# A change to a kernel

A Trainium2 kernel in Tile. Each change is traced through the code before it is run; then its result is given, and at the end why.

## The inputs

From the reference program:

~~~python
D_MODEL = 1024
BATCH = 1
SEQ = 512
DEPTH = 1
RET_HEADS = 4
RET_DK = 128
RET_DV = 128
RET_CHUNK = 128
ROPE_BASE = 10000.0
ATT_Q_HEADS = 8
ATT_KV_HEADS = 2
ATT_GROUP = ATT_Q_HEADS // ATT_KV_HEADS
ATT_HEAD_DIM = 64
WINDOW = 128
ATT_BLOCK = 128
NUM_BUCKETS = 32
MAX_DISTANCE = 128
N_EXPERTS = 32
TOP_K = 4
D_FF = D_MODEL
SWIGLU_ALPHA = 1.702
SWIGLU_LIMIT = 7.0
MOE_BLOCK = 128
PLE_DIM = 256
EPS = 1e-5
RET_WIDTH = RET_HEADS * RET_DV
ATT_WIDTH = ATT_Q_HEADS * ATT_HEAD_DIM
MIX_WIDTH = RET_WIDTH + ATT_WIDTH
IN_SIZES = (RET_HEADS * RET_DK, RET_HEADS * RET_DK, RET_HEADS * RET_DV, RET_WIDTH,
            ATT_Q_HEADS * ATT_HEAD_DIM, ATT_KV_HEADS * ATT_HEAD_DIM, ATT_KV_HEADS * ATT_HEAD_DIM)
IN_WIDTH = sum(IN_SIZES)
kernel_name = "hymba_retention_swa_sinks_moe_ple"
_drawn_inputs = setup_inputs
def setup_inputs(seed: int = 0) -> dict:
    key = jax.random.key(seed)
    ks = jax.random.split(key, 24)
    def nrm(k, shape, scale):
        return jax.random.normal(k, shape, jnp.float32) * scale
    return {
        "x": nrm(ks[0], (BATCH, SEQ, D_MODEL), 1.0),
        "p": nrm(ks[1], (DEPTH, BATCH, SEQ, PLE_DIM), 1.0),
        "positions": (jnp.arange(SEQ, dtype=jnp.int32)[None, :]
                      + jax.random.randint(ks[2], (BATCH, 1), 0, 1024, jnp.int32)),
        "rel_bias_table": nrm(ks[3], (NUM_BUCKETS, ATT_Q_HEADS), 0.5),
        "g_mix_norm": 1.0 + nrm(ks[4], (DEPTH, D_MODEL), 0.01),
        "w_in": nrm(ks[5], (DEPTH, D_MODEL, IN_WIDTH), D_MODEL ** -0.5),
        "b_in": nrm(ks[6], (DEPTH, IN_WIDTH), 0.01),
        "ret_norm_g": 1.0 + nrm(ks[7], (DEPTH, RET_HEADS, RET_DV), 0.01),
        "att_sinks": nrm(ks[8], (DEPTH, ATT_Q_HEADS), 0.5),
        "w_out": nrm(ks[9], (DEPTH, MIX_WIDTH, D_MODEL), MIX_WIDTH ** -0.5),
        "g_moe_norm": 1.0 + nrm(ks[10], (DEPTH, D_MODEL), 0.01),
        "w_router": nrm(ks[11], (DEPTH, D_MODEL, N_EXPERTS), D_MODEL ** -0.5),
        "b_router": nrm(ks[12], (DEPTH, N_EXPERTS), 0.01),
        "w_up": nrm(ks[13], (DEPTH, N_EXPERTS, D_MODEL, 2 * D_FF), D_MODEL ** -0.5),
        "b_up": nrm(ks[14], (DEPTH, N_EXPERTS, 2 * D_FF), 0.01),
        "w_down": nrm(ks[15], (DEPTH, N_EXPERTS, D_FF, D_MODEL), D_FF ** -0.5),
        "b_down": nrm(ks[16], (DEPTH, N_EXPERTS, D_MODEL), 0.01),
        "w_ple_gate": nrm(ks[17], (DEPTH, D_MODEL, D_MODEL), D_MODEL ** -0.5),
        "w_ple_proj": nrm(ks[18], (DEPTH, PLE_DIM, D_MODEL), PLE_DIM ** -0.5),
        "g_ple_norm": 1.0 + nrm(ks[19], (DEPTH, D_MODEL), 0.01),
        "g_final": 1.0 + nrm(ks[20], (D_MODEL,), 0.01),
    }
def setup_inputs(seed=0):
    import zlib
    import numpy as np
    out = dict(_drawn_inputs(seed))
    spreads = {}
    factors = {'ret_norm_g': 17.658,
     'att_sinks': 200.0,
     'b_router': 9.798,
     'b_up': 28.083,
     'b_down': 116.868,
     'g_ple_norm': 200.0,
     'g_final': 200.0,
     'g_mix_norm': 3.163,
     'b_in': 3.503,
     'g_moe_norm': 15.839}
    for name, (base, spread) in spreads.items():
        noise = np.random.default_rng([zlib.crc32(name.encode()), seed]).standard_normal(out[name].shape)
        drawn = base * np.exp(spread * noise) if base else spread * noise
        out[name] = __import__('jax').numpy.asarray(drawn.astype(out[name].dtype))
    for name, factor in factors.items():
        out[name] = (out[name] * factor).astype(out[name].dtype)
    return out
~~~

## The kernel

This version passes the check below. Parts that the changes do not touch are left out, as marked.

~~~python
import math
from contextlib import ExitStack, nullcontext
from types import SimpleNamespace
import numpy as np
import concourse.bass as bass
import concourse.tile as tile
from concourse import bass_utils, mybir
from concourse._compat import with_exitstack
F32 = mybir.dt.float32
F32R = mybir.dt.float32r
BF16 = mybir.dt.bfloat16
I32 = mybir.dt.int32
# ... lines 13 to 15 left out
AX = mybir.AxisListType
PSUM = bass.MemoryType.PSUM
DRAM = bass.MemoryType.DRAM
P = 128
S = 512
NT = S // P
D = 1024
KD = D // P
E = 32
FF = 1024
HR = 4
NEG = -1.0e30
EPS = 1e-5
ALPHA = 1.702
LIMIT = 7.0
S_MAX = float(ALPHA * LIMIT / (1.0 + math.exp(-ALPHA * LIMIT)))
CAP = 96
RAW1, RAW2, RAW3 = 3, 5, 4
# ... lines 34 to 40 stand in the diff
CAPS = 64
def _constants():
    c = np.zeros((P, C_N), np.float64)
    r = np.arange(P)
    c[:, C_ID:C_ID + P] = np.eye(P)
    c[:, C_CAUS:C_CAUS + P] = r[:, None] <= r[None, :]
    c[:, C_IOTA:C_IOTA + P] = r[None, :] - FAR
    c[:, C_TRI:C_TRI + P] = r[:, None] < r[None, :]
    for j in range(383):
        dist = 255 - j
        if 0 <= dist < 128:
            if dist < 16:
                b = dist
            else:
                nf = np.float32(dist)
                b = 16 + int(np.float32(np.log(np.float32(nf / np.float32(16)))) / np.float32(math.log(8.0)) * np.float32(16))
                b = min(b, 31)
            c[b, C_REV + j] = 1.0
        else:
            c[32, C_REV + j] = NEG
    half = np.arange(64, dtype=np.float32)
    c[:, C_INV:C_INV + 64] = (np.float64(10000.0) ** (-(half / np.float32(64)).astype(np.float64)))[None, :]
    t = (np.arange(NT)[None, :, None] * P + r[:, None, None] + 1).astype(np.float64)
    g = 1.0 - 2.0 ** (-5.0 - np.arange(HR))
    c[:, C_KS:C_KS + 16] = (g[None, None, :] ** (-t) * 128.0 ** -0.5).reshape(P, 16)
    c[:, C_OS:C_OS + 16] = (g[None, None, :] ** t).reshape(P, 16)
    c[:, C_SGN] = np.where(r % 64 < 32, 1.0, -1.0)
    c[:, C_IO32:C_IO32 + E] = np.arange(E)[None, :]
    c[:, C_SEL:C_SEL + E] = np.tile(np.eye(E), (4, 1))
    for i in range(NT):
        c[:, C_VB + 2 * i] = i * P - 512
# ... lines 72 to 84 stand in the diff
                 att_sinks, w_out, g_moe_norm, w_router, b_router, w_up, b_up, w_down, b_down,
                 w_ple_gate, w_ple_proj, g_ple_norm, g_final, consts, out):
    nc = tc.nc
    x, p = x[0], p[0, 0]
    w_in, w_out, w_router = w_in[0], w_out[0], w_router[0]
    w_up, w_down, b_up, b_down = w_up[0], w_down[0], b_up[0], b_down[0]
    w_ple_gate, w_ple_proj = w_ple_gate[0], w_ple_proj[0]
    x_v = x.rearrange("(i p) d -> p i d", p=P)
    dram = ctx.enter_context(tc.tile_pool(name="dram", bufs=1, space=DRAM))
# ... lines 94 to 99 stand in the diff
        kw = {}
        if space is not None:
            kw["space"] = space
        if side is not None:
            kw["side"] = side
        return stack.enter_context(tc.tile_pool(name=name, bufs=bufs, reuse_waits="tile", **kw))
    const = pool(ctx, "const")
    rawp = pool(ctx, "rawp", RAW1)
    whp = pool(ctx, "whp", 3)
    wlp = pool(ctx, "wlp", 3)
    small = pool(ctx, "small", 3)
    cst = const.tile([P, C_REV], F32, name="cst")
    nc.scalar.dma_start(out=cst[:, 0:P], in_=consts[:, 0:P])
    ident = cst[:, C_ID:C_ID + P]
    R = SimpleNamespace(eid={})
# ... lines 115 to 118 left out
    def split(raw, parts=None, dst=None):
# ... lines 120 to 126 left out
        for src, to in parts:
            R.split_act = nc.scalar.activation(to(wh), src(raw), AF.Copy)
            R.split_dve = nc.vector.tensor_tensor(out=to(wl), in0=src(raw), in1=to(wh).bitcast(F32), op=ALU.subtract)
# ... lines 130 to 136 left out
        nc.sync.dma_start(out=t.rearrange("p (k c) -> p k c", k=8),
                          in_=w_in[:, 2560:2816].rearrange("(k p) c -> p k c", p=P))
    def w_ret(h, k0):
        def load(t):
            tv = t.rearrange("p (k s c) -> p k s c", k=4, s=4)
            src = w_in[k0 * P:(k0 + 4) * P, :].rearrange("(k p) c -> p k c", p=P)
            for s in range(4):
                c0 = s * 512 + h * P
                nc.sync.dma_start(out=tv[:, :, s, :], in_=src[:, :, c0:c0 + P])
        return load
    def expert_of(w, t):
# ... lines 148 to 154 stand in the diff
            nc.sync.dma_start(out=t, in_=expert_of(w_up, e)[k * P:(k + 1) * P, :])
        return load
    def w_down_piece(e, f):
        def load(t):
            nc.sync.dma_start(out=t.rearrange("p (k c) -> p k c", k=2),
                              in_=expert_of(w_down, e)[f * 2 * P:(f + 1) * 2 * P, :].rearrange("(k p) c -> p k c", p=P))
        return load
    def w_proj_piece(t):
        nc.sync.dma_start(out=t.rearrange("p (k c) -> p k c", k=2),
                          in_=w_ple_proj.rearrange("(k p) c -> p k c", p=P))
# ... lines 165 to 181 left out
    def prefetch(after=None):
        if free and state["next"] < min(len(pieces), state["limit"]):
            t, pl_ = raw_tile()
            if after is not None:
                nc.scalar.activation(t[:, 0:1], after[:, 0:1], AF.Copy)
# ... lines 187 to 201 left out
    def bcast(pl_, src, n, name, eng=None, bufs=1):
        t = pl_.tile([P, n], F32, name=name, bufs=bufs)
        (eng or nc.gpsimd).dma_start(out=t, in_=src.rearrange("(o n) -> o n", o=1).broadcast_to([P, n]))
        return t
    def rstd(ss, n, width, mul=None, table=False):
        v = small.tile([P, width], F32, name=f"rs_v{width}")
        y = small.tile([P, width], F32, name=f"rs_y{width}")
        t = small.tile([P, width], F32, name=f"rs_t{width}")
# ... lines 210 to 216 left out
        else:
            nc.vector.tensor_scalar(y.bitcast(I32), v.bitcast(I32), -0.5, float(0x5f3759df), op0=ALU.mult, op1=ALU.add)
# ... lines 219 to 227 left out
        if not table:
            vyy()
            w = small.tile([P, width], F32, name=f"rs_w{width}")
# ... lines 231 to 236 left out
    def sumsq(src, junk):
        ss = small.tile([P, 1], F32, name="ss")
        nc.scalar.activation(junk, src, AF.Square, accum_out=ss)
        return ss
    def split_ps(t, hi, lo):
        nc.scalar.activation(hi, t, AF.Copy)
        return nc.vector.tensor_tensor(out=lo, in0=t, in1=hi.bitcast(F32), op=ALU.subtract)
    def split_t(tp, src, hi, lo, n=KD):
        for g in range(0, n, 4):
            m = min(4, n - g)
            t = tp.tile([P, 4, P], F32, name="tp")
            for j in range(m):
                nc.tensor.transpose(out=t[:, j, :], in_=src[:, (g + j) * P:(g + j + 1) * P], identity=ident)
            ins = split_ps(t[:, 0:m, :], hi[:, g:g + m, :], lo[:, g:g + m, :])
        return ins
    def mm3(o, lhs, rhs, first, last):
# ... lines 253 to 255 left out
        nc.tensor.matmul(o, lhsT=ah, rhs=bl, start=False, stop=last)
    def mm4(o, lhs, rhs, first, last):
        for a, b in ((0, 0), (1, 0), (0, 1)):
            for k in range(4):
                nc.tensor.matmul(o, lhsT=lhs(k)[a], rhs=rhs(k)[b], start=(first and (a, b, k) == (0, 0, 0)),
                                 stop=(last and (a, b, k) == (0, 1, 3)))
# ... lines 262 to 270 left out
    tp = pool(px, "tpp", 2, PSUM)
# ... lines 272 to 278 left out
    bias_c = const.tile([P, 16], F32, name="bias_c")
    pos_i = const.tile([P, NT], I32, name="pos_i")
# ... lines 281 to 290 left out
    warm = small.tile([P, 1], F32, name="warm", bufs=1)
    nc.vector.memset(warm, 1.0)
    nc.scalar.activation(warm, warm, AF.Sqrt)
    nc.scalar.dma_start(out=cst[:, P:C_REV], in_=consts[:, P:C_REV])
    nc.gpsimd.dma_start(out=pos_i, in_=positions[0].rearrange("(i p) -> p i", p=P))
    sink_b = bcast(const, att_sinks[0], 8, "sink_b")
    for i in range(NT):
# ... lines 298 to 300 left out
        split_t(tp, xn, xh[:, :, i * P:(i + 1) * P], xl[:, :, i * P:(i + 1) * P])
# ... lines 302 to 315 left out
    nc.gpsimd.dma_start(out=rng_b, in_=ret_norm_g.rearrange("o h d -> o (h d)").broadcast_to([P, 512]))
    def side_tables():
        rev_c = at2.tile([P, 512], F32, name="s_sb")[:, 0:384]
        nc.scalar.dma_start(out=rev_c, in_=consts[:, C_REV:C_N])
        tab = at2.tile([P, 512], F32, name="pT")[:, 0:P]
        nc.vector.memset(tab, 0.0)
        nc.vector.memset(tab[32:33, :], 1.0)
        tab8 = small.tile([32, 8, 1], F32, name="tab8", bufs=1)
        nc.gpsimd.dma_start(out=tab8, in_=rel_bias_table.rearrange("b (h o) -> b h o", o=1))
        nc.vector.tensor_copy(out=tab[0:32, :].rearrange("p (h r) -> p h r", r=16), in_=tab8.broadcast_to([32, 8, 16]))
# ... lines 326 to 331 left out
        t = tp.tile([P, 4, P], F32, name="tp")
        nc.tensor.transpose(out=t[:, 0, :], in_=vec, identity=ident)
        nc.vector.tensor_copy(out=bias_c, in_=t[:, 0, 0:16])
        t = tp.tile([P, 4, P], F32, name="tp")
        nc.tensor.matmul(t[:, 0:3, :], lhsT=tab, rhs=rev_c, start=True, stop=True)
        rev = at2.tile([P, 512], F32, name="s_sb")[:, 0:384]
        nc.vector.tensor_copy(out=rev, in_=flat(t[:, 0:3, :]))
        nc.gpsimd.dma_start(out=rev_d, in_=rev.rearrange("p (o j) -> p o j", o=1).broadcast_to([P, 8, 384]))
        nc.gpsimd.dma_start(out=band, in_=bass.AP(tensor=rev_d.tensor, offset=rev_d.offset + 127,
                                                  ap=[[383, P], [P * 384, 8], [1, 256]]))
    def attention_in():
# ... lines 343 to 350 left out
        t = tp.tile([P, 4, P], F32, name="tp")
        for i in range(NT):
            nc.tensor.transpose(out=t[:, i, :], in_=avT[:, i * P:(i + 1) * P], identity=ident)
# ... lines 354 to 366 left out
    def rotary_tables():
        pos_f = small.tile([P, NT], F32, name="pos_f", bufs=1)
        nc.vector.tensor_copy(out=pos_f, in_=pos_i)
        ang = rp.tile([P, 2, 256], F32, name="qkT").rearrange("p a b -> p (a b)")[:, 0:256].rearrange("p (i d) -> p i d", i=NT)
        for i in range(NT):
            nc.vector.tensor_scalar(ang[:, i, :], cst[:, C_INV:C_INV + 64], pos_f[:, i:i + 1], None, op0=ALU.mult)
# ... lines 373 to 377 left out
        for dst, shift in ((sin, 0.0), (cos, 0.25)):
# ... lines 379 to 392 left out
            with tc.issue_after(R.sqrt.ins):
                nc.scalar.activation(dst, red, AF.Sin)
        nc.vector.tensor_scalar(nsin, sin, -1.0, None, op0=ALU.mult)
    def attention(nb):
# ... lines 397 to 399 left out
        for kv in range(2):
            rows = slice(kv * 64, kv * 64 + 64)
            o_ps = oap.tile([P, 4, P], F32, name="o_ps")
            sm = small.tile([P, 4], F32, name="sm")
            mx = small.tile([P, 4], F32, name="mx")
            nmx = small.tile([P, 4], F32, name="nmx")
            for gp in range(2):
                h0 = kv * 4 + gp * 2
                g2 = slice(gp * 2, gp * 2 + 2)
                s_ps = sps.tile([P, 512], F32, name="s_ps").rearrange("p (a b) -> p a b", a=2)
                for g in range(2):
                    nc.tensor.matmul(s_ps[:, g, 0:nk * P], lhsT=aqT[rows, gp * 2 + g, nb * P:(nb + 1) * P],
                                     rhs=akT[rows, k0:k0 + nk * P], start=True, stop=True)
# ... lines 413 to 416 left out
                nc.vector.tensor_reduce(out=mx[:, g2], in_=s_sb[:, :, 0:nk * P], op=ALU.max, axis=AX.X)
                nc.vector.tensor_tensor(out=mx[:, g2], in0=mx[:, g2], in1=sink_b[:, h0:h0 + 2], op=ALU.max)
                nc.vector.tensor_scalar(nmx[:, g2], mx[:, g2], -1.0, None, op0=ALU.mult)
                for g in range(2):
                    c = gp * 2 + g
                    nc.scalar.activation(s_sb[:, g, 0:nk * P], s_sb[:, g, 0:nk * P], AF.Exp, bias=nmx[:, c:c + 1],
                                         accum_out=sm[:, c:c + 1])
                t = tp.tile([P, 4, P], F32, name="tp")
                for g in range(2):
                    for kb in range(nk):
                        nc.tensor.transpose(out=t[:, g * nk + kb, :], in_=s_sb[:, g, kb * P:(kb + 1) * P], identity=ident)
                pT = at2.tile([P, 512], F32, name="pT").rearrange("p (a b) -> p a b", a=4)
                nc.any.tensor_copy(out=pT[:, 0:2 * nk], in_=t[:, 0:2 * nk])
                for g in range(2):
                    for kb in range(nk):
                        nc.tensor.matmul(o_ps[:, gp * 2 + g, 0:64], lhsT=pT[:, g * nk + kb, :],
                                         rhs=av[:, k0 // P + kb, rows], start=(kb == 0), stop=(kb == nk - 1))
            es = small.tile([P, 4], F32, name="es")
            nc.vector.tensor_tensor(out=es, in0=sink_b[:, kv * 4:kv * 4 + 4], in1=mx, op=ALU.subtract)
            nc.scalar.activation(es, es, AF.Exp)
            nc.vector.tensor_tensor(out=es, in0=es, in1=sm, op=ALU.add)
            nc.vector.reciprocal(out=es, in_=es)
            nc.vector.tensor_tensor(
                out=o_sb[:, kv * 256:(kv + 1) * 256].rearrange("p (g d) -> p g d", g=4),
                in0=o_ps[:, :, 0:64], in1=es.rearrange("p (g o) -> p g o", o=1).broadcast_to([P, 4, 64]), op=ALU.mult)
        split_t(tp, o_sb, mix[nb][0][:, 4:8, :], mix[nb][1][:, 4:8, :], n=4)
    caus = cst[:, C_CAUS:C_CAUS + P]
    ks = cst[:, C_KS:C_KS + 16].rearrange("p (i h) -> p i h", h=HR)
    osc = cst[:, C_OS:C_OS + 16].rearrange("p (i h) -> p i h", h=HR)
    b_v = b_in[0:1, 0:2048].rearrange("o (s c) -> o s c", s=4)
    def retention(h):
        bias = rp.tile([P, 4, P], F32, name="bias", bufs=1)
        nc.gpsimd.dma_start(out=bias, in_=b_v[:, :, h * P:(h + 1) * P].broadcast_to([P, 4, P]))
# ... lines 450 to 452 left out
        for grp in range(2):
            i0 = grp * 2
            u = rp.tile([P, 2, 512], F32, name="u")
            for ii in range(2):
                tok = slice((i0 + ii) * P, (i0 + ii + 1) * P)
# ... lines 458 to 466 left out
            i2 = slice(i0, i0 + 2)
            for t_o, t_i, tab_ in ((0, 1, nsin), (1, 0, sin)):
                nc.gpsimd.tensor_tensor(
                    out=rbv[:, :, :, t_o, :], in0=uv[:, :, :, t_i, :],
                    in1=tab_[:, i2].rearrange("p i (o d) -> p i o d", o=1).broadcast_to([P, 2, 2, 64]), op=ALU.mult)
            nc.vector.tensor_tensor(
                out=ra.rearrange("p i (a d) -> p i a d", a=4), in0=u[:, :, 0:256].rearrange("p i (a d) -> p i a d", a=4),
                in1=cos[:, i2].rearrange("p i (o d) -> p i o d", o=1).broadcast_to([P, 2, 4, 64]), op=ALU.mult)
            nc.vector.tensor_tensor(out=ra, in0=ra, in1=rb, op=ALU.add)
            t = tp.tile([P, 4, P], F32, name="tp")
            for a in range(2):
                for ii in range(2):
                    nc.tensor.transpose(out=t[:, a * 2 + ii, :], in_=ra[:, ii, a * P:(a + 1) * P], identity=ident)
            qkT = rp.tile([P, 2, 256], F32, name="qkT")
            nc.scalar.activation(flat(qkT), flat(t), AF.Copy)
            vs = rp.tile([P, 2, P], F32, name="vs")
            nc.gpsimd.tensor_tensor(out=vs, in0=u[:, :, 256:384], in1=ks[:, i2, h:h + 1].broadcast_to([P, 2, P]),
# ... lines 484 to 486 left out
            nc.gpsimd.tensor_tensor(
                out=gt, in0=gt, in1=rng_b[:, h * P:(h + 1) * P].rearrange("p (o d) -> p o d", o=1).broadcast_to([P, 2, P]),
                op=ALU.mult)
            o_ps = orp.tile([P, 4, P], F32, name="or_ps")
            for ii in range(2):
                n = i0 + ii
                cs = slice(ii * P, (ii + 1) * P)
# ... lines 494 to 509 left out
            ss = small.tile([P, 2], F32, name="ss2")
            for ii in range(2):
                junk = rp.tile([P, P], F32, name="junk", bufs=1)
                nc.scalar.activation(junk, o_ps[:, ii, :], AF.Square, scale=osc[:, i0 + ii, h:h + 1],
# ... lines 514 to 516 left out
            nc.vector.tensor_tensor(out=y, in0=o_ps[:, 0:2, :], in1=rs.rearrange("p (i o) -> p i o", o=1).broadcast_to([P, 2, P]),
                                    op=ALU.mult)
            nc.vector.tensor_tensor(out=y, in0=y, in1=gt, op=ALU.mult)
            t = tp.tile([P, 4, P], F32, name="tp")
            for ii in range(2):
                nc.tensor.transpose(out=t[:, ii, :], in_=y[:, ii, :], identity=ident)
# ... lines 523 to 537 left out
    rt = pool(right, "rt", side="right")
# ... lines 539 to 544 left out
    R.bias = rt.tile([P, 1536], F32R, name="bias")
    sv = b_raw[:, 0:1024].rearrange("p (c t) -> p c t", t=2)[:, :, 1]
    nc.gpsimd.tensor_scalar(sv, sv, 1.0, None, op0=ALU.add)
    b_hi = whp.tile([P, 2048], F32R, name="wh")
    nc.scalar.activation(b_hi[:, 0:1536], b_raw[:, 0:1536], AF.Copy)
    for r0 in (0, 64):
        nc.gpsimd.memset(b_raw[r0:r0 + E, 0:1536], 0.0)
    nc.vector.scalar_tensor_tensor(R.bias, in0=b_hi[:, 0:1536].bitcast(F32), scalar=cst[:, C_SGN:C_SGN + 1],
                                   in1=b_raw[:, 0:1536], op0=ALU.mult, op1=ALU.add)
    state["limit"] = n_moe
    while free:
        prefetch()
    free.append(b_pool)
    prefetch()
# ... lines 559 to 569 stand in the diff
    nc.gpsimd.memset(same, 0.0)
    for v in range(2):
        nc.gpsimd.memset(same[v * 64:v * 64 + 64, v * 64:v * 64 + 64], 1.0)
# ... lines 573 to 588 stand in the diff
        eng.tensor_copy(out=v[..., 4], in_=r0)
        eng.tensor_tensor(out=r1, in0=r0, in1=v[..., 4], op=ALU.subtract)
        eng.tensor_copy(out=v[..., 5], in_=r1)
    tl = pool(px, "tl", 2, side="right")
    h1 = tl.tile([P, NT, D], F32, name="h1", bufs=1)
    for i in range(NT):
        nc.gpsimd.dma_start(out=h1[:, i, :], in_=x_v[:, i, :])
    g_moe = xe[1]
    nc.gpsimd.dma_start(out=g_moe, in_=g_moe_norm[0].rearrange("(o n) -> o n", o=1).broadcast_to([P, D]))
    b_rt = bcast(tl, b_router[0], E, "b_rt")
    wr = tl.tile([P, KD, E], F32, name="wr", bufs=1)
    nc.gpsimd.dma_start(out=wr, in_=w_router.rearrange("(k p) e -> p k e", p=P))
# ... lines 601 to 607 stand in the diff
        top_f = small.tile([P, 4], F32, name="top_f")
        nv = small.tile([P, 1], F32, name="nv")
        gk = small.tile([P, 4], F32, name="gk")
        gs = small.tile([P, 1], F32, name="gs")
# ... lines 612 to 618 stand in the diff
        nc.vector.tensor_reduce(out=msk, in_=oh.rearrange("p k e -> p e k"), op=ALU.add, axis=AX.X)
        nc.vector.tensor_copy(out=msk_b[:, i, :], in_=msk)
        nc.gpsimd.tensor_scalar(nv, top_v[:, 0:1], -1.0, None, op0=ALU.mult)
# ... lines 622 to 627 stand in the diff
            nc.tensor.matmul(o, lhsT=ones_b, rhs=msk_b[:, j, :], start=(j == 0), stop=False)
        nc.tensor.matmul(o, lhsT=tri_b, rhs=msk_b[:, i, :], start=(i == 0), stop=True)
        nc.vector.scalar_tensor_tensor(posm[:, i, :], in0=msk, scalar=-FAR, in1=o, op0=ALU.mult, op1=ALU.add)
        nc.vector.tensor_scalar(v_all[:, i, 0:2, 2], o[:, 0:2], -1.0, None, op0=ALU.mult)
        og = tl.tile([P, 4, E], F32, name="og", bufs=1)
        nc.gpsimd.tensor_tensor(out=og, in0=oh, in1=gk.rearrange("p (k o) -> p k o", o=1).broadcast_to([P, 4, E]), op=ALU.mult)
        nc.vector.tensor_reduce(out=gates[:, i, :], in_=og.rearrange("p k e -> p e k"), op=ALU.add, axis=AX.X)
        fill_v(v_all[:, i, 0:2], None, gates[:, i, 0:2], tl.tile([P, 2], F32, name="r0"), tl.tile([P, 2], F32, name="r1"),
               nc.gpsimd)
    lg = tl.tile([P, NT, E], F32, name="lg", bufs=1)
    hs = [[None, None] for _ in range(NT)]
    for c in range(2):
        cs = slice(c * 512, (c + 1) * 512)
        ws = {1: next_piece(), 0: next_piece()}
        for i in range(NT):
            tok = slice(i * P, (i + 1) * P)
# ... lines 644 to 652 left out
            t = tp.tile([P, 4, P], F32, name="tp")
            for j in range(4):
                k = c * 4 + j
                nc.tensor.transpose(out=t[:, j, :], in_=h1[:, i, k * P:(k + 1) * P], identity=ident)
            hs[i][c] = small.tile([P, 1], F32, name="hs", bufs=8)
            ht = tl.tile([P, 4, P], F32, name="hT")
            nc.scalar.activation(flat(ht), h1[:, i, cs], AF.Square, scale=1.0 / 32.0, accum_out=hs[i][c])
            nc.scalar.activation(ht, t, AF.Copy)
# ... lines 661 to 665 left out
            else:
                nc.vector.tensor_tensor(out=lg[:, i, :], in0=o, in1=lg[:, i, :], op=ALU.add)
                xn = tl.tile([P, D], F32, name="xn")
                for cc in range(2):
                    cs = slice(cc * 512, (cc + 1) * 512)
                    nc.gpsimd.tensor_tensor(out=xn[:, cs], in0=h1[:, i, cs], in1=g_moe[:, cs], op=ALU.mult)
                r = rstd(hs[i], None, 1)
                R.last_act = nc.scalar.activation(xn, xn, AF.Copy, scale=r)
                logits = tl.tile([P, E], F32, name="logits")
                nc.vector.scalar_tensor_tensor(logits, in0=lg[:, i, :], scalar=r, in1=b_rt, op0=ALU.mult, op1=ALU.add)
# ... lines 676 to 706 stand in the diff
                                     in_=xg.rearrange("s (h d) -> (s h) d", h=h),
                                     in_offset=bass.IndirectOffsetOnAxis(ap=idx[0:n, :], axis=0),
                                     bounds_check=S * h - 1, oob_is_err=False)
    def prep(src):
        h, l = R.sa.tile([P, KD, P], F32R, name="xTh", bufs=1), R.sa.tile([P, KD, P], F32R, name="xTl", bufs=1)
        R.prep = split_t(R.tp, src, h, l)
        return h, l
    def transposed64(src, dst, scale=1.0):
        t = R.tp.tile([P, 4, P], F32, name="tp")
        for j in range(4):
            nc.tensor.transpose(out=t[:, j, :], in_=src[:, j * P:(j + 1) * P], identity=ident)
        nc.scalar.activation(dst.rearrange("p (v j) s -> p j v s", v=2), t.rearrange("p j (v s) -> p j v s", v=2), AF.Copy,
                             scale=scale)
        return dst
    def prep64(src):
        h = R.sa.tile([P, KD, P], F32R, name="xTh", bufs=1).bitcast(F32)[:, 0:4, :]
        return transposed64(src, h.rearrange("p j (v s) -> p (j v) s", v=2))
    def act_t64(a):
        return transposed64(a, R.sb.tile([P, KD, 64], F32, name="aT64", bufs=1), 1.0 / ALPHA)
    def add_bias(o, e, c0, n, **kw):
# ... lines 727 to 733 stand in the diff
    def up(xT, piece, e):
        h = [up_tile(), up_tile()]
        for k in range(KD):
            wh, wl = piece(k)
            for a, w in ((xT[0], wh), (xT[1], wh), (xT[0], wl)):
                for n in range(4):
                    nc.tensor.matmul(h[n // 2][:, n % 2 * 512:n % 2 * 512 + 512], lhsT=a[:, k, :],
                                     rhs=w[:, n * 512:(n + 1) * 512], start=(k == 0 and a is xT[0] and w is wh), stop=False)
        add_bias(h, e, 0, 1024, start=False, stop=True)
# ... lines 743 to 749 stand in the diff
        n = w.shape[1] // 2
        for c in range(0, n, 512):
            for v in range(2):
                nc.tensor.matmul(o[v * 64:v * 64 + 64, c:c + 512], lhsT=xT[:, k, :], rhs=w[:, v * n + c:v * n + c + 512],
                                 start=False, stop=last, tile_position=(0, v * 64))
    def up64(xT, e):
        h = up_tile()
        bias64(h, e, 0)
        for k in range(KD):
            whole_piece(lambda w: pairs64(h, xT, k, w, k == KD - 1))
# ... lines 760 to 769 left out
    def act(h):
        sg = R.sb.tile([P, FF], F32, name="sg", bufs=1)
        a = R.sb.tile([P, FF], F32, name="a", bufs=1)
        for v, h_ in enumerate(h):
            hv = h_.rearrange("p (c t) -> p c t", t=2)
            cs = slice(v * 512, (v + 1) * 512)
            nc.scalar.activation(sg[:, cs], hv[:, :, 0], AF.Silu, scale=ALPHA)
# ... lines 777 to 782 left out
    def act_t(a, dst=None):
        h, l = dst or [R.sb.tile([P, KD, P], F32R, name=n, bufs=1) for n in ("aTh", "aTl")]
        for g in range(2):
            t = R.tp.tile([P, 4, P], F32, name="tp")
            for j in range(4):
                k = g * 4 + j
                nc.tensor.transpose(out=t[:, j, :], in_=a[:, k * P:(k + 1) * P], identity=ident)
            g4 = slice(g * 4, g * 4 + 4)
            nc.scalar.activation(h[:, g4, :], t, AF.Copy, scale=1.0 / ALPHA)
# ... lines 792 to 805 left out
                                         start=False, stop=(k == KD - 1 and w is wl))
        return o
    def gated(o, gate):
        y = R.sb.tile([P, D], F32, name="y")
        nc.scalar.activation(y[:, 0:o.shape[1]], o, AF.Copy, scale=gate)
        return y
    def scatter(y, idx, n, h=1):
        nc.gpsimd.indirect_dma_start(out=acc.rearrange("s (h d) -> (s h) d", h=h),
                                     out_offset=bass.IndirectOffsetOnAxis(ap=idx[0:n, :], axis=0),
                                     in_=y[0:n, 0:D // h], in_offset=None, bounds_check=S * h - 1, oob_is_err=False,
# ... lines 816 to 826 stand in the diff
        nc.tensor.matmul(o, lhsT=ones_b, rhs=msk_b[:, j, :], start=(j == 0), stop=(j == NT - 1))
    key = tl.tile([P, E], F32, name="key", bufs=1)
    nc.vector.scalar_tensor_tensor(key, in0=o, scalar=float(E), in1=cst[:, C_KEY:C_KEY + E], op0=ALU.mult, op1=ALU.add)
    cmp = tl.tile([P, E], F32, name="cmp", bufs=1)
# ... lines 831 to 850 stand in the diff
    nb_f = tl.tile([P, NT, E], F32, name="nb_f", bufs=1)
    for j in range(NT):
        nc.vector.tensor_scalar(nb_f[:, j, :], more, float(j * P), None, op0=ALU.is_gt)
    nb_s = tl.tile([P, E], F32, name="msk")
    nc.vector.tensor_reduce(out=nb_s, in_=nb_f.rearrange("p j e -> p e j"), op=ALU.add, axis=AX.X)
    nc.vector.tensor_copy(out=nblk, in_=nb_s)
    nb_m = small.tile([P, 1], F32, name="nb_m", bufs=1)
# ... lines 858 to 880 stand in the diff
        R.sb = pool(stack, f"{tag}_sb", 2)
        R.up = pool(stack, f"{tag}_up", 2, PSUM)
        if dn:
            R.dn = pool(stack, f"{tag}_dn", 1, PSUM)
        R.tp = pool(stack, f"{tag}_tp", 2, PSUM)
    mx = ctx.enter_context(ExitStack())
    open_pools(mx, "moe")
    with tc.issue_after(R.last.ins), tc.issue_after(R.last_act.ins):
        ahead = [next_piece() for _ in range(2)]
        with tc.issue_after(R.split_dve.ins):
            xT = prep(xe[0])
        nc.scalar.activation(warm, warm, AF.Silu)
    with tc.issue_after(R.prep.ins):
        ahead.append(next_piece())
    aT = None
    for e in range(E + 1):
        if e < E:
            def piece(k, e=e):
                if ahead:
# ... lines 900 to 912 stand in the diff
        if e == E:
            tmp = raw_tile()
            p_sb = tmp[0][:, 0:D].rearrange("p (i d) -> p i d", i=NT)
            nc.sync.dma_start(out=p_sb, in_=p.rearrange("(i p) d -> p i d", p=P))
            state["limit"] = n_moe + 3
            for _ in range(3):
                prefetch(after=y)
            ph, pl = halves(raw_tile(F32R)[0], 2)
            for i in range(NT):
                split_t(R.tp, p_sb[:, i, :], ph[:, :, i * P:(i + 1) * P], pl[:, :, i * P:(i + 1) * P], n=2)
            aT = aT_last
        if e > 0:
            big = BIG[e - 1]
            y = gated(down(aT, lambda f: next_piece(), e - 1) if big else down64(aT, e - 1), routes[e - 1][1])
            scatter(y, routes[e - 1][0], CAP if big else P, 1 if big else 2)
        if e < E - 1:
            aT = act_t(a) if BIG[e] else act_t64(a)
# ... lines 930 to 933 left out
    def project(ps, js):
        for j in js:
            for c in range(2):
                tok = slice(j * P, (j + 1) * P)
# ... lines 938 to 940 left out
        for j in js:
            nc.scalar.activation(proj[j], ps[:, (j - js[0]) * D:(j - js[0] + 1) * D], AF.Copy)
    project(R.dn.tile([P, D], F32, name="dn"), (0,))
# ... lines 944 to 948 left out
    any_v = nc.values_load(any_blk[0:1, 0:1], min_val=0, max_val=NT)
    with tc.If(any_v > 0), ExitStack() as sx:
        open_pools(sx, "ovf", False)
        ov = pool(sx, "ovf")
        nc.vector.tensor_tensor(out=posm, in0=posm, in1=cap_r.rearrange("p (o e) -> p o e", o=1).broadcast_to([P, NT, E]),
                                op=ALU.subtract)
        for i in range(NT):
            nc.gpsimd.dma_start(out=pos_d.rearrange("e p i -> p e i")[:, :, i], in_=posm[:, i, :])
            nc.gpsimd.dma_start(out=gate_d.rearrange("e p i -> p e i")[:, :, i], in_=gates[:, i, :])
        pe = ov.tile([P, NT], F32, name="pe")
        ge = ov.tile([P, NT], F32, name="ge")
        with tc.For_i(0, E, 1) as ev:
            n_e = nc.values_load(nblk[0:1, bass.ds(ev, 1)], min_val=0, max_val=NT)
            nc.sync.dma_start(out=pe, in_=pos_d[bass.ds(ev, 1), :, :].rearrange("o p i -> p (o i)"))
            nc.sync.dma_start(out=ge, in_=gate_d[bass.ds(ev, 1), :, :].rearrange("o p i -> p (o i)"))
            nc.vector.tensor_scalar(pe, pe, float(P), None, op0=ALU.add)
            with tc.For_i(0, n_e, 1):
                nc.vector.tensor_scalar(pe, pe, -float(P), None, op0=ALU.add)
                v = ov.tile([P, NT, 6], BF16, name="v")
                for c in range(2):
                    nc.vector.tensor_copy(out=v[:, :, c], in_=vb[:, :, c])
                nc.vector.tensor_scalar(v[:, :, 2], pe, -1.0, -FAR, op0=ALU.mult, op1=ALU.add)
                fill_v(v, None, ge, ov.tile([P, NT], F32, name="r0"), ov.tile([P, NT], F32, name="r1"), nc.vector)
                idx, gate = route(pe.rearrange("p (i o) -> p i o", o=1), v)
                xd = R.sb.tile([P, D], F32, name="y")
                nc.gpsimd.memset(xd, 0.0)
                gather(idx, xd, P)
                xTd = prep(xd)
                def product(o, lhs, w, b, plus, c0=0):
                    for n in range(o.shape[1] // 512):
                        os = slice(n * 512, (n + 1) * 512)
                        cs = slice(c0 + n * 512, c0 + (n + 1) * 512)
                        for k in range(KD):
                            t = t_f[:, 0:512]
                            nc.sync.dma_start(out=t, in_=w[bass.ds(ev, 1), k * P:(k + 1) * P, cs].rearrange("o p c -> p (o c)"))
# ... lines 984 to 986 left out
                        nc.sync.dma_start(out=bt, in_=b[bass.ds(ev, 1), cs].broadcast_to([P, 512]))
# ... lines 988 to 997 left out
                scatter(gated(od, gate), idx, P)
    ep2 = pool(ctx, "ep2", 2)
    mm = pool(ctx, "mm_e", 1, PSUM)
    tp = pool(ctx, "tp_e", 2, PSUM)
    for i in range(NT):
        ld = nc.sync.dma_start(out=h2[i], in_=acc[i * P:(i + 1) * P, :])
    with tc.issue_after(ld.ins):
# ... lines 1005 to 1009 left out
    free += [t[1] for t in (last, tmp, tf, tr)]
    hT = {}
    ss1 = {}
    def transposed(i):
        hT[i] = ep2.tile([P, KD, P], F32R, name="hh"), ep2.tile([P, KD, P], F32R, name="hl")
        split_t(tp, h2[i], *hT[i])
    def gate(i, c, parts=1):
        n = 512 // parts
        for j in range(parts):
            cs = slice(c * 512 + j * n, c * 512 + (j + 1) * n)
# ... lines 1020 to 1024 left out
            with tc.issue_after(R.split_act.ins):
                nc.scalar.activation(sig, ps, AF.Sigmoid)
            nc.vector.tensor_tensor(out=proj[i][:, cs], in0=proj[i][:, cs], in1=sig, op=ALU.mult)
            ss = small.tile([P, 1], F32, name="ss_e", bufs=8)
            nc.scalar.activation(sig, proj[i][:, cs], AF.Square, scale=1.0 / 32.0, accum_out=ss)
            nc.gpsimd.tensor_tensor(out=proj[i][:, cs], in0=proj[i][:, cs], in1=g_ple[:, cs], op=ALU.mult)
            ss1.setdefault(i, []).append(ss)
    def finish(i):
# ... lines 1033 to 1038 left out
        for c in range(2):
            cs = slice(c * 512, (c + 1) * 512)
            ss.append(small.tile([P, 1], F32, name="ss_f", bufs=4))
            nc.vector.scalar_tensor_tensor(h2[i][:, cs], in0=proj[i][:, cs], scalar=r, in1=h2[i][:, cs], op0=ALU.mult,
                                           op1=ALU.add)
            nc.scalar.activation(proj[i][:, cs], h2[i][:, cs], AF.Square, scale=1.0 / 32.0, accum_out=ss[c])
            nc.gpsimd.tensor_tensor(out=h2[i][:, cs], in0=h2[i][:, cs], in1=g_fin[:, cs], op=ALU.mult)
        r = rstd(ss, None, 1)
        for c in range(2):
            cs = slice(c * 512, (c + 1) * 512)
            o = ep2.tile([P, 512], F32, name="o", bufs=4)
            if c == 0:
                nc.scalar.activation(o, h2[i][:, cs], AF.Copy, scale=r)
# ... lines 1052 to 1092 left out
~~~

## The check

Each version is built for the chip and then run in the instruction-level simulator with its race detector on. The run must end, and the outputs must be finite and agree with the reference within bounds. A version can fail by a data race, a semaphore race, a deadlock, NaN or inf, wrong values, a read of memory that it has not written, or a refusal by the build. The simulator fills memory that was never written with NaN and refuses most reads of bytes that still belong to an earlier tile. Tile gives a tile its slot at its first write; tiles of one tag take their slots in the order in which the code first writes them, while other ready work may be reordered; a deadlock over slots is found when the kernel is built.

## Change 1, to the kernel above

~~~diff
--- before.py
+++ after.py
@@ -34,7 +34,7 @@
 FAR = 1000.0
 C_ID, C_CAUS, C_IOTA, C_TRI = 0, 128, 256, 384
 C_INV, C_KS, C_OS, C_IO32, C_SEL, C_VB, C_BASE = 512, 576, 592, 608, 640, 672, 680
-C_BASE2, C_SGN, C_HALF, C_EID, C_KEY, C_RANK, C_REV, C_N = 688, 696, 697, 698, 704, 736, 768, 1152
+C_SGN, C_HALF, C_EID, C_TOK, C_KEY, C_REV, C_N = 696, 697, 698, 700, 704, 736, 1120
 BIG = [c == "L" for c in "LL" + "SLLSL" * 5 + "SLLLS"]
 NBIG = sum(BIG)
 RANK = [sum(BIG[:t]) if BIG[t] else NBIG + t - sum(BIG[:t]) for t in range(len(BIG))]
@@ -72,13 +72,11 @@
         c[:, C_VB + 2 * i + 1] = r
     c[:, C_BASE] = 512
     c[:, C_BASE + 1] = r
-    c[:, C_BASE2] = 512
-    c[:, C_BASE2 + 1] = r % 64
     c[:, C_HALF] = r // 64
     c[:, C_EID] = (r % E) / 4
     c[:, C_KEY:C_KEY + E] = -np.arange(E)[None, :]
     c[:, C_KEY:C_KEY + 2] += np.array([[65536, 32768]])
-    c[:, C_RANK:C_RANK + E] = np.array(RANK)[None, :]
+    c[:, C_TOK:C_TOK + NT] = np.arange(NT)[None, :] * P + r[:, None] - 512
     return c.astype(np.float32)
 @with_exitstack
 def hymba_kernel(ctx, tc, x, p, positions, rel_bias_table, g_mix_norm, w_in, b_in, ret_norm_g,
@@ -94,6 +92,7 @@
     acc = dram.tile([S, D], F32, name="acc")
     xg = dram.tile([S, D], F32, name="xg")
     rev_d = dram.tile([P, 8, 384], F32, name="rev_d")
+    slot_d = [dram.tile([CAP * E, 2], F32, name=f"slot_d{k}") for k in range(4)]
     pos_d = dram.tile([E, P, NT], F32, name="pos_d")
     gate_d = dram.tile([E, P, NT], F32, name="gate_d")
     def pool(stack, name, bufs=1, space=None, side=None):
@@ -148,7 +147,8 @@
         if t < 2:
             return w[t]
         if t not in R.eid:
-            R.eid[t] = nc.values_load(R.eid_i[0:1, t:t + 1], engines=[mybir.EngineType.SP], min_val=0, max_val=E - 1)
+            r = RANK[t]
+            R.eid[t] = nc.values_load(R.eid_i[0:1, r:r + 1], engines=[mybir.EngineType.SP], min_val=0, max_val=E - 1)
         return w[bass.ds(R.eid[t], 1)].rearrange("o k c -> (o k) c")
     def w_up_piece(e, k):
         def load(t):
@@ -559,11 +559,11 @@
     ident_b = const.tile([P, P], BF16, name="ident_b")
     tri_b = const.tile([P, P], BF16, name="tri_b")
     ones_b = const.tile([P, P], BF16, name="ones_b")
-    base_b = const.tile([P, 16], BF16, name="base_b")
+    base_b = const.tile([P, 6], BF16, name="base_b")
     nc.gpsimd.tensor_copy(out=ident_b, in_=ident)
     nc.gpsimd.tensor_copy(out=tri_b, in_=cst[:, C_TRI:C_TRI + P])
     nc.gpsimd.memset(ones_b, 1.0)
-    nc.gpsimd.tensor_copy(out=base_b, in_=cst[:, C_BASE:C_BASE + 16])
+    nc.gpsimd.tensor_copy(out=base_b, in_=cst[:, C_BASE:C_BASE + 6])
     sel = const.tile([P, E], F32R, name="sel")
     nc.scalar.activation(sel[:, 0:2], cst[:, C_SEL:C_SEL + 2], AF.Copy)
     same = const.tile([P, P], F32, name="same")
@@ -573,16 +573,20 @@
     iota = cst[:, C_IOTA:C_IOTA + P]
     io32 = cst[:, C_IO32:C_IO32 + E]
     vb = cst[:, C_VB:C_VB + 8].rearrange("p (i c) -> p i c", c=2)
-    pg = rt.tile([P, NT, 2 * E], F32, name="pg")
-    posm, gates = pg[:, :, 0:E], pg[:, :, E:2 * E]
-    posp = rt.tile([P, NT, E], F32, name="posp")
+    posm = rt.tile([P, NT, E], F32, name="posm")
+    gates = rt.tile([P, NT, E], F32, name="gates")
     cap_r = rt.tile([P, E], F32, name="cap_r")
     R.eid_i = rt.tile([P, E], I32, name="eid_i")
     msk_b = rt.tile([P, NT, E], BF16, name="msk_b")
-    v_all = rt.tile([P, NT, E, 6], BF16, name="v_all")
+    v_all = rt.tile([P, NT, 2, 6], BF16, name="v_all")
+    pay = rt.tile([P, NT, 4, 2], F32, name="pay")
+    slots = rt.tile([P, E, 2], F32, name="slots")
+    slot_i = rt.tile([P, E], I32, name="slot_i")
     nblk = rt.tile([P, E], I32, name="nblk")
     xe = [rt.tile([P, D], F32, name=f"xe{j}") for j in range(2)]
     nc.gpsimd.memset(xe[0], 0.0)
+    for k in range(4):
+        nc.gpsimd.dma_start(out=slot_d[k].rearrange("(s e) c -> s (e c)", e=E), in_=xe[0][0:CAP, 0:2 * E])
     def fill_v(v, pos_neg, gate, r0, r1, eng):
         eng.tensor_copy(out=v[..., 3], in_=gate)
         eng.tensor_tensor(out=r0, in0=gate, in1=v[..., 3], op=ALU.subtract)
@@ -601,7 +605,11 @@
     nc.gpsimd.tensor_tensor(out=wr, in0=wr, in1=bias_c[:, 6:14].rearrange("p (k o) -> p k o", o=1).broadcast_to([P, KD, E]),
                             op=ALU.mult)
     for c in range(2):
-        nc.gpsimd.tensor_copy(out=v_all[:, :, :, c], in_=vb[:, :, c:c + 1].broadcast_to([P, NT, E]))
+        nc.gpsimd.tensor_copy(out=v_all[:, :, :, c], in_=vb[:, :, c:c + 1].broadcast_to([P, NT, 2]))
+    oh_all = tl.tile([P, NT, 4, E], F32, name="oh_all", bufs=1)
+    nc.gpsimd.memset(slots, 0.0)
+    for k in range(4):
+        nc.gpsimd.tensor_copy(out=pay[:, :, k, 0], in_=cst[:, C_TOK:C_TOK + NT])
     def route_tile(i, logits):
         top_v = small.tile([P, 8], F32, name="top_v")
         top_i = small.tile([P, 8], U32, name="top_i")
@@ -612,7 +620,7 @@
         nc.vector.max(out=top_v, in_=logits)
         nc.vector.max_index(out=top_i, in_max=top_v, in_values=logits)
         nc.vector.tensor_copy(out=top_f, in_=top_i[:, 0:4])
-        oh = tl.tile([P, 4, E], F32, name="oh")
+        oh = oh_all[:, i]
         nc.vector.tensor_tensor(out=oh, in0=io32.rearrange("p (o e) -> p o e", o=1).broadcast_to([P, 4, E]),
                                 in1=top_f.rearrange("p (k o) -> p k o", o=1).broadcast_to([P, 4, E]), op=ALU.is_equal)
         msk = tl.tile([P, E], F32, name="msk")
@@ -622,6 +630,7 @@
         nc.scalar.activation(gk, top_v[:, 0:4], AF.Exp, bias=nv, accum_out=gs)
         nc.vector.reciprocal(out=gs, in_=gs)
         nc.vector.tensor_scalar(gk, gk, gs, None, op0=ALU.mult)
+        nc.gpsimd.tensor_copy(out=pay[:, i, :, 1], in_=gk)
         t = tp.tile([P, 4, P], F32, name="tp")
         o = t[:, 0, 0:E]
         for j in range(i):
@@ -676,31 +685,21 @@
                 nc.sync.dma_start(out=xg[tok, :], in_=xn)
                 nc.sync.dma_start(out=acc[tok, :], in_=h1[:, i, :])
                 route_tile(i, logits)
-    def route(posm_ap, v_ap, big=True):
+    def route(posm_ap, v_ap):
         sm = R.sa.tile([P, NT, P], BF16, name="slot_m")
-        if big:
-            nc.vector.tensor_tensor(out=sm, in0=iota.rearrange("p (o s) -> p o s", o=1).broadcast_to([P, NT, P]),
-                                    in1=posm_ap.broadcast_to([P, NT, P]), op=ALU.is_equal)
-        else:
-            nc.vector.tensor_tensor(out=sm.rearrange("p i (u s) -> p i u s", u=2),
-                                    in0=iota[:, 0:64].rearrange("p (o u s) -> p o u s", o=1, u=1).broadcast_to([P, NT, 2, 64]),
-                                    in1=posm_ap.rearrange("p i (o u) -> p i o u", o=1).broadcast_to([P, NT, 2, 64]),
-                                    op=ALU.is_equal)
-        b0 = 0 if big else C_BASE2 - C_BASE
+        nc.vector.tensor_tensor(out=sm, in0=iota.rearrange("p (o s) -> p o s", o=1).broadcast_to([P, NT, P]),
+                                in1=posm_ap.broadcast_to([P, NT, P]), op=ALU.is_equal)
         t = R.tp.tile([P, 4, P], F32, name="tp")
-        idx = small.tile([P, 1], I32, name="idx", bufs=8)
-        ig = small.tile([P, 2], F32, name="ig", bufs=8)
+        idx = small.tile([P, 1], I32, name="idx", bufs=4)
+        ig = small.tile([P, 2], F32, name="ig", bufs=4)
         for c in range(2):
             o = t[:, 0, c * 3:c * 3 + 3]
-            nc.tensor.matmul(o, lhsT=ident_b, rhs=base_b[:, b0 + c * 3:b0 + c * 3 + 3], start=True, stop=False)
+            nc.tensor.matmul(o, lhsT=ident_b, rhs=base_b[:, c * 3:c * 3 + 3], start=True, stop=False)
             for i in range(NT):
                 nc.tensor.matmul(o, lhsT=sm[:, i, :], rhs=v_ap[:, i, c * 3:c * 3 + 3], start=False, stop=(i == NT - 1))
             nc.vector.tensor_reduce(out=ig[:, c:c + 1], in_=o, op=ALU.add, axis=AX.X)
             if c == 0:
-                if big:
-                    R.last = nc.vector.tensor_copy(out=idx, in_=ig[:, 0:1])
-                else:
-                    nc.vector.tensor_scalar(idx, ig[:, 0:1], 2.0, cst[:, C_HALF:C_HALF + 1], op0=ALU.mult, op1=ALU.add)
+                R.last = nc.vector.tensor_copy(out=idx, in_=ig[:, 0:1])
         return idx, ig[:, 1:2]
     def gather(idx, dst, n, h=1):
         return nc.gpsimd.indirect_dma_start(out=dst[0:n, 0:D // h], out_offset=None,
@@ -727,7 +726,7 @@
         for c in range(0, n, 512):
             for v in range(2):
                 rows = slice(v * 64, v * 64 + 64)
-                nc.tensor.matmul(o[v][:, c:c + 512], lhsT=sel[rows, e:e + 1].broadcast_to([64, P]),
+                nc.tensor.matmul(o[v][:, c:c + 512], lhsT=sel[rows, RANK[e]:RANK[e] + 1].broadcast_to([64, P]),
                                  rhs=R.bias[rows, c0 + c:c0 + c + 512], **kw)
     def up_tile():
         return R.up.tile([P, 1024], F32, name="up")
@@ -743,7 +742,7 @@
         return h
     def bias64(o, e, c0):
         s2 = R.sa.tile([P, P], F32R, name="sel2")
-        nc.scalar.activation(s2, same, AF.Copy, scale=sel[:, e:e + 1].bitcast(F32))
+        nc.scalar.activation(s2, same, AF.Copy, scale=sel[:, RANK[e]:RANK[e] + 1].bitcast(F32))
         for c in range(0, o.shape[1], 512):
             nc.tensor.matmul(o[:, c:c + 512], lhsT=s2, rhs=R.bias[:, c0 + c:c0 + c + 512], start=True, stop=False)
     def pairs64(o, xT, k, w, last):
@@ -816,11 +815,15 @@
                                      compute_op=ALU.add)
     R.sa, R.sb, R.tp = tl, tl, tp
     routes = {}
-    def static_route(e):
-        routes[e] = route((posm if e < 2 else posp)[:, :, e:e + 1], v_all[:, :, e, :], BIG[e])
+    def static_gather(e):
+        if e < 2:
+            routes[e] = route(posm[:, :, e:e + 1], v_all[:, :, e, :])
+        else:
+            r = RANK[e]
+            routes[e] = slot_i[:, r:r + 1], slots[:, r, 1:2]
         R.last_pool = gather(routes[e][0], xe[e % 2], CAP if BIG[e] else P, 1 if BIG[e] else 2)
-    static_route(0)
-    static_route(1)
+    static_gather(0)
+    static_gather(1)
     t = tp.tile([P, 4, P], F32, name="tp")
     o = t[:, 0, 0:E]
     for j in range(NT):
@@ -831,20 +834,35 @@
     kc = small.tile([P, 2], F32, name="kc", bufs=1)
     nc.vector.tensor_tensor(out=cmp, in0=key, in1=cst[:, C_SEL:C_SEL + E], op=ALU.mult)
     nc.vector.tensor_reduce(out=kc[:, 0:1], in_=cmp, op=ALU.add, axis=AX.X)
+    lt = tl.tile([P, E], BF16, name="lt", bufs=1)
+    nc.vector.tensor_scalar(lt, key, kc[:, 0:1], None, op0=ALU.is_lt)
+    rank4 = t[:, 2, 0:E]
+    nc.tensor.matmul(rank4, lhsT=ones_b, rhs=lt, start=True, stop=True)
     nc.vector.tensor_scalar(cmp, key, kc[:, 0:1], None, op0=ALU.is_gt)
     nc.vector.tensor_reduce(out=kc[:, 1:2], in_=cmp, op=ALU.add, axis=AX.X)
-    perm = rt.tile([P, 2 * E], F32, name="perm")
-    nc.gpsimd.memset(perm, 0.0)
-    nc.vector.tensor_scalar(perm[:, 0:E], cst[:, C_RANK:C_RANK + E], kc[:, 1:2], None, op0=ALU.is_equal)
+    perm = tl.tile([P, E], F32, name="perm", bufs=1)
+    nc.vector.tensor_scalar(perm, io32, kc[:, 1:2], None, op0=ALU.is_equal)
     u = t[:, 1, 0:E]
-    nc.tensor.matmul(u, lhsT=cst[:, C_EID:C_EID + 1].broadcast_to([P, P]), rhs=perm[:, 0:E], start=True, stop=True)
+    nc.tensor.matmul(u, lhsT=cst[:, C_EID:C_EID + 1].broadcast_to([P, P]), rhs=perm, start=True, stop=True)
+    base_r = tl.tile([P, 1, E], F32, name="base_r", bufs=1)
+    nc.vector.tensor_scalar(base_r[:, 0, :], rank4, 0.25, FAR * E, op0=ALU.mult, op1=ALU.add)
+    val = tl.tile([P, NT, E], F32, name="val", bufs=1)
+    nc.vector.scalar_tensor_tensor(val, in0=posm, scalar=float(E), in1=base_r.broadcast_to([P, NT, E]), op0=ALU.mult,
+                                   op1=ALU.add)
+    nc.vector.tensor_tensor(out=oh_all, in0=oh_all, in1=val.rearrange("p i (k e) -> p i k e", k=1).broadcast_to([P, NT, 4, E]),
+                            op=ALU.mult)
+    dest_f = small.tile([P, NT * 4], F32, name="dest_f", bufs=1)
+    nc.vector.tensor_reduce(out=dest_f, in_=oh_all.rearrange("p i k e -> p (i k) e"), op=ALU.add, axis=AX.X)
+    dest = small.tile([P, NT * 4], I32, name="dest", bufs=1)
+    nc.vector.tensor_copy(out=dest, in_=dest_f)
+    for i in range(NT):
+        for k in range(4):
+            nc.gpsimd.indirect_dma_start(
+                out=slot_d[k], out_offset=bass.IndirectOffsetOnAxis(ap=dest[:, i * 4 + k:i * 4 + k + 1], axis=0),
+                in_=pay[:, i, k, :], in_offset=None, bounds_check=CAP * E - 1, oob_is_err=False)
     nc.vector.tensor_copy(out=R.eid_i, in_=u)
     R.order = nc.scalar.activation(sel[:, 2:E], perm[:, 2:E], AF.Copy)
-    lt = tl.tile([P, E], BF16, name="lt", bufs=1)
-    nc.vector.tensor_scalar(lt, key, kc[:, 0:1], None, op0=ALU.is_lt)
-    u = t[:, 2, 0:E]
-    nc.tensor.matmul(u, lhsT=ones_b, rhs=lt, start=True, stop=True)
-    nc.vector.tensor_scalar(cap_r, u, 4.0 * NBIG - 2.0, None, op0=ALU.is_lt)
+    nc.vector.tensor_scalar(cap_r, rank4, 4.0 * NBIG - 2.0, None, op0=ALU.is_lt)
     nc.vector.tensor_scalar(cap_r, cap_r, float(CAP - CAPS), float(CAPS), op0=ALU.mult, op1=ALU.add)
     more = tl.tile([P, E], F32, name="cmp", bufs=1)
     nc.vector.tensor_tensor(out=more, in0=o, in1=cap_r, op=ALU.subtract)
@@ -858,23 +876,16 @@
     nc.vector.tensor_reduce(out=nb_m, in_=nb_s, op=ALU.max, axis=AX.X)
     any_blk = rt.tile([P, 1], I32, name="any_blk")
     nc.vector.tensor_copy(out=any_blk, in_=nb_m)
-    nc.vector.tensor_copy(out=perm[E:2 * E, E:2 * E], in_=perm[E:2 * E, 0:E])
-    nc.vector.memset(perm[E:2 * E, 0:E], 0.0)
-    t = tp.tile([P, 4, P], F32, name="tp")
-    for i in range(NT):
-        nc.tensor.transpose(out=t[0:2 * E, i, :], in_=pg[:, i, :], identity=ident)
-    pgT = tl.tile([2 * E, NT, P], F32, name="pgT", bufs=1)
-    nc.scalar.activation(pgT, t[0:2 * E], AF.Copy)
-    t = tp.tile([P, 4, P], F32, name="tp")
-    for i in range(NT):
-        nc.tensor.matmul(t[:, i, 0:2 * E], lhsT=pgT[:, i, :], rhs=perm[0:2 * E, :], start=True, stop=True)
-    nc.vector.tensor_copy(out=posp, in_=t[:, :, 0:E])
-    gp = tl.tile([P, NT, E], F32, name="gp", bufs=1)
-    nc.scalar.activation(gp, t[:, :, E:2 * E], AF.Copy)
-    ts_ = slice(2, E)
-    nc.gpsimd.tensor_scalar(v_all[:, :, ts_, 2], posp[:, :, ts_], -1.0, -FAR, op0=ALU.mult, op1=ALU.add)
-    fill_v(v_all[:, :, ts_], None, gp[:, :, ts_], tl.tile([P, NT, E - 2], F32, name="s0", bufs=1),
-           tl.tile([P, NT, E - 2], F32, name="s1", bufs=1), nc.gpsimd)
+    tab = tl.tile([P, 4, 2 * E], F32, name="tab", bufs=1)
+    for k in range(4):
+        nc.gpsimd.dma_start(out=tab[0:CAP, k, :], in_=slot_d[k].rearrange("(s e) c -> s (e c)", e=E))
+    R.slots = nc.vector.tensor_reduce(out=slots.rearrange("p e c -> p (e c)")[0:CAP], in_=tab[0:CAP].rearrange("p k f -> p f k"),
+                                      op=ALU.add, axis=AX.X)
+    nc.gpsimd.dma_start(out=slots[64:P, NBIG:E, :], in_=slots[0:64, NBIG:E, :])
+    nc.vector.tensor_scalar(slot_i[0:CAP, 0:NBIG], slots[0:CAP, 0:NBIG, 0], 512.0, None, op0=ALU.add)
+    half = tl.tile([P, E], F32, name="cmp", bufs=1)[:, NBIG:E]
+    nc.vector.tensor_scalar(half, slots[:, NBIG:E, 0], 2.0, 1024.0, op0=ALU.mult, op1=ALU.add)
+    nc.vector.tensor_scalar(slot_i[:, NBIG:E], half, cst[:, C_HALF:C_HALF + 1], None, op0=ALU.add)
     px.close()
     def open_pools(stack, tag, dn=True):
         R.sa = pool(stack, f"{tag}_sa", 2)
@@ -900,13 +911,12 @@
                     return ahead.pop(0)
                 with tc.issue_after(R.act.ins) if (e, k) == (1, 2) else nullcontext():
                     return next_piece()
+            if e + 2 < E:
+                static_gather(e + 2)
             h = up(xT, piece, e) if BIG[e] else up64(xT, e)
             a = act(h)
             if e + 1 < E:
                 xT = (prep if BIG[e + 1] else prep64)(xe[(e + 1) % 2])
-            if e + 2 < E:
-                with tc.issue_after(R.split_dve.ins):
-                    static_route(e + 2)
         if e == E - 1:
             last = raw_tile()
             aT_last = act_t64(a)
~~~

### Trace

1. The diff, hunk by hunk.
- Constants: `C_BASE2` and `C_RANK` go, `C_TOK` = 700..703 is added, `C_REV` = 736, `C_N` = 1120.
- DRAM: four tiles `slot_d{k}` of [3072, 2].
- `expert_of`, `add_bias`, `bias64`: the column is `RANK[t]` instead of `t`.
- `base_b` has 6 columns.
- `rt`: `posm` and `gates` are separate; `v_all` holds 2 experts; `pay`, `slots`, `slot_i` are new; `slot_d` is zeroed from `xe[0]`.
- `oh_all` (2 KiB per partition) replaces `oh`; `pay` is filled.
- `route` loses its small branch; `idx` and `ig` have `bufs=4`.
- `static_gather` reads `slot_i` and `slots` for e ≥ 2.
- `rank4` moves up; `perm` goes by rank; 16 indirect scatters go into `slot_d`.
- The `pgT`/`posp` block is replaced by a readback into `tab`, a copy within `slots`, and the writes of `slot_i`.
- Main loop: `static_gather(e + 2)` moves from after `prep` to before `up`.

2. Constants. `C_N - C_REV` = 384 matches `rev_c`, and the largest column written is 736 + 382 < 1120. `C_TOK` lies between `C_EID` (698) and `C_KEY` (704..735), inside `cst[:, 0:736]`. The host array `consts` is built in lines left out.

3. `BIG` has 2 + 25 + 5 = 32 entries. NBIG = 2 + 15 + 3 = 20, so 12 experts are small. RANK for t = 0..7 is 0, 1, 20, 2, 3, 21, 4, 5. With `perm[p, r] = (r == rank of p % 32)`, `u[r]` sums four partitions of `id/4` and gives the expert of rank r. `R.eid_i` and `sel` read at `RANK[e]` therefore select what the old code found at column `e`. The key offsets 65536 and 32768 exceed 512·32, so experts 0 and 1 keep ranks 0 and 1 and `sel[:, 0:2]` stays valid.

4. PSUM tile `t`. `o`, `u` and `rank4` share one bank. `rank4` and `u` are single matmuls with `start=True`, issued after the group for `o` has ended. The Trainium skill, "PSUM — Partial Sum Buffer", states that `first_mm` clears the written-bits and leaves the data. Nothing accumulates onto `o` again, so the later `more = o - cap_r` reads the true counts.

5. Scatter index. For a chosen expert `posm` = pos − 1000, so `val` = 32·pos − 32000 + rank + 32000 = 32·pos + rank. This is row `(s e)` with s = pos and e = rank, exact in fp32. Within one `slot_d[k]` each (pos, rank) belongs to one token, so indices are unique. A pos ≥ 96 gives an index above 3071, and `bounds_check` drops it. The source `pay[:, i, k, :]` has field 0 written from `C_TOK` and field 1 from `gk` in `route_tile`, both before the scatter.

6. Zeroing. `xe[0][0:96, 0:64]` is read after `memset(xe[0], 0.0)` and before `static_gather(0)` overwrites it. All three accesses name the tile `xe0`, so Tile orders them. The zeroing, the scatters and the readback all name `slot_d[k]`.

7. Slot tables. An empty slot sums to 0, so `slot_i` = 512 > 511 for a big rank and is dropped. For a small rank it is 2·0 + 1024 + half > 1023, also dropped. A filled small slot gives 2·token + half. The copy `slots[0:64, 20:32]` → `slots[64:128, 20:32]` touches disjoint partitions and replaces positions 64..95, which `CAPS` = 64 sends to the overflow path. The big gate `slots[:, r, 1:2]` on partitions 96..127 is covered by `memset(slots, 0.0)`. `slot_i[96:128, 0:20]` is never written, but big experts read only `idx[0:96]`. `half` takes tag `cmp` with `bufs=1` after `more`, whose last reader is the `nb_f` loop; that loop does not depend on `half`, so the slot frees. `route` now runs twice outside the overflow branch, which four slots of `idx` cover.

8. The moved gather. The destination is `xe[e % 2]`, two fixed tiles of pool `rt` (`bufs=1`, names `xe0` and `xe1`). They are allocated once, so no rotation separates experts. Does each buffer get read before the next gather into it is traced? Before the loop:
- `static_gather(0)` writes `xe[0]` with the tokens of expert 0.
- `static_gather(1)` writes `xe[1]` with the tokens of expert 1.
- `xT = prep(xe[0])` consumes expert 0.

9. Trip e = 0. `static_gather(2)` writes `xe[0]`, already consumed by the `prep` above, which is harmless. `up(xT, piece, 0)` runs, and `prep(xe[1])` reads expert 1 correctly.

10. Trip e = 1. `static_gather(3)` writes `xe[1]`, which was consumed in trip 0. `BIG[2]` is false, so `prep64(xe[(1 + 1) % 2])` reads `xe[0]`, holding position 2 from trip 0. This is correct too.

11. A middle trip and the last. At e = 14 the gather of 16 goes to `xe[0]`. Its previous content, 14, was read at the end of trip 13. The `prep` of trip 14 reads `xe[1]`, written in trip 13 with 15. At e = 29 the gather of 31 goes to `xe[1]`, whose content 29 was read in trip 28. Trip 30 reads it with `prep64`, since `BIG[31]` is false. The gather of trip e uses parity e and the `prep` uses parity e + 1, so the two never meet within a trip. The suspicion is closed by `xT = (prep if BIG[e + 1] else prep64)(xe[(e + 1) % 2])` of the preceding trip.

12. Unwritten rows of `xe`. Dropped indices and rows 96..127 keep old contents. `xe[0]` was zeroed and `xe[1]` is `g_moe`, fully loaded, so these values are finite. Their gate is 0 and their scatter index is out of bounds, so nothing reaches `acc`.

13. Legality. The scatter offsets `dest[:, c:c + 1]` and the gather offsets `slot_i[0:n, r:r + 1]` are int32 columns in SBUF at 4-byte offsets, and the indirect DMAs issue from GpSimd as the Trainium skill, "DMA: Bandwidth & Descriptors", requires. Each new VectorE instruction has at most one PSUM input, and its SBUF inputs start at partition 0. The GpSimd copies into `pay` touch SBUF only. The in-place product on `oh_all` covers identical elements and follows every reader in `route_tile`.

14. Space. `rt` loses `posp` (512 B), `perm` (256 B) and most of `v_all` (1536 → 96 B), and gains 128 + 256 + 128 B. `tl` gains about 4 KiB (`oh_all` 2048, `tab` 1024, `val` 512, `base_r` and `perm` 128 each). It loses `oh` (1024), `pgT` (2048), `gp` (512) and `s0`/`s1` (960), so the net change is slightly negative.

15. Removed ordering. `issue_after(R.split_dve.ins)` held the VectorE work of `route` behind a split, and the loop has no such work left. The gather of trip e waits on `slot_i` and on the `prep` of trip e − 1. The scatter to `acc` in trip e − 1 does not depend on it, so no cycle forms on the GpSimd queue. The overflow branch still reads the unpermuted `posm`, `gates`, `cap_r` and `nblk`, all indexed by expert id.

16. Weighing. No step led to a fault. The riskiest new access is the DRAM round trip: 16 indirect scatters of 8-byte rows into `slot_d[k]`, then the readback into `tab`. It is closed by the zeroing DMA, `bounds_check=CAP * E - 1` and the shared tile name. The residual risk lies in the lines left out and in the build's treatment of these small scatters. The version is expected to pass.

Verdict before the run: it passes the check (chance of passing: 70 in 100).

### Result

The version passed the check. It also gave the right result on a Trainium2 chip.

## Why change 1 passed

A near version read memory that it had not written, or went out of bounds:

~~~text
RuntimeError: Attempt to read data for sbuf tensor slots_2051 (id: 333) accessed memory that's potentially conflicting with
  - aqT_275 (line 314, id: 55)
~~~

From that version to this one:

~~~diff
--- before.py
+++ after.py
@@ -608,4 +608,5 @@
         nc.gpsimd.tensor_copy(out=v_all[:, :, :, c], in_=vb[:, :, c:c + 1].broadcast_to([P, NT, 2]))
     oh_all = tl.tile([P, NT, 4, E], F32, name="oh_all", bufs=1)
+    nc.gpsimd.memset(slots, 0.0)
     for k in range(4):
         nc.gpsimd.tensor_copy(out=pay[:, :, k, 0], in_=cst[:, C_TOK:C_TOK + NT])
~~~

The exposed place is the gate of a big expert, `slots[:, r, 1:2]`. `gated` uses it as `scale=gate` in an activation over `y[:, 0:o.shape[1]]`, so it is read on all 128 partitions.

The reduce writes only `slots.rearrange("p e c -> p (e c)")[0:CAP]`, partitions 0..95. The copy into `slots[64:P, NBIG:E, :]` fills partitions 64..127 for ranks 20..31 alone. Partitions 96..127 of ranks 0..19 have one writer, `nc.gpsimd.memset(slots, 0.0)`. Ranks 2..19 are read, since experts 0 and 1 still use `route`.

The old code had no such gap: the gate `ig[:, 1:2]` came from a reduce over all partitions.

The near version lacks only that memset. Its message refuses a read of `slots_2051` on bytes that conflict with `aqT_275`, an earlier tile. The rule is the check's: most reads of bytes that still belong to an earlier tile are refused. The message names no instruction; the reader is likely `gated` for position 3 (rank 2), the first big expert served from `slots`.

In that version the stale scale would reach only rows 96..127 of `y`, which `scatter` leaves out through `y[0:n, 0:D // h]` with n = 96. Its effect on a chip is not run.

The trace in hindsight. Step 7 decided it: it named `memset(slots, 0.0)` as the cover for `slots[:, r, 1:2]` on partitions 96..127. Step 16 ranked the DRAM round trip as riskiest instead.

Step 3 is false in the last entry of its list: position 7 opens the second "SLLSL" and is small, so `RANK[7]` is 20 + 7 − 5 = 22, not 5. Step 12 gives the wrong reason for rows 96..127 of a big expert: no scatter index is read for them, since `scatter` takes `idx[0:n, :]` with n = 96.

Step 14 holds on a recount. `lt` existed before and only moved; `tl` gains 2048 + 1024 + 512 + 128 + 128 = 3840 B and loses 4544 B, a net −704 B; `rt` changes by 512 − 512 − 256 − 1440 = −1696 B. The two pools together change by −2400 B.

Step 2 rested on left-out lines for `consts`. The result settles the doubt on the 8-byte scatters, in the build and on a chip.

To carry over. When a computed per-partition operand is replaced by a table filled only up to a capacity such as `[0:CAP]`, list each reader's partition range. A scale read on all 128 partitions needs a writer for the rest, even if those output rows are later dropped.
